# A change to a kernel

A Trainium2 kernel in raw Bass. Each change is traced through the code before it is run; then its result is given, and at the end why.

## The inputs

From the reference program:

~~~python
D_MODEL = 1024
BATCH = 1
SEQ = 1024
DEPTH = 2
CHUNK = 64
HEAD_DIM = 64
N_HEADS_A = 8
N_HEADS_B = 8
D_A = N_HEADS_A * HEAD_DIM
D_B = N_HEADS_B * HEAD_DIM
D_MIX = D_A + D_B
IN_COLS = 2 * D_A + 3 * D_B
GMLP_BLOCK = 128
ATT_LEFT_CHUNKS = 8
ATT_BAND = (ATT_LEFT_CHUNKS + 1) * CHUNK
REL_CLIP = 128
N_REL = 2 * REL_CLIP + 1
CONV_WIDTH = 31
D_CONV = D_MODEL
D_FF = ((-(-8 * D_MODEL // 3)) + 255) // 256 * 256
N_EVEN = (DEPTH + 1) // 2
N_ODD = DEPTH // 2
EPS = 1e-6
NEG_INF = -1e30
kernel_name = "hybrid_gmlp_relattn_conformerconv_encoder"
_drawn_inputs = setup_inputs
def setup_inputs(seed: int = 0) -> dict:
    key = jax.random.key(seed)
    ks = jax.random.split(key, 24)
    f32 = jnp.float32
    nrm = lambda k, shape, scale: jax.random.normal(k, shape, f32) * scale
    return {
        "x": nrm(ks[0], (BATCH, SEQ, D_MODEL), 1.0),
        "w_in": nrm(ks[1], (N_EVEN, D_MODEL, IN_COLS), D_MODEL ** -0.5),
        "w_out": nrm(ks[2], (N_EVEN, D_MIX, D_MODEL), D_MIX ** -0.5),
        "a_ln_g": 1.0 + nrm(ks[3], (N_EVEN, D_A), 0.05),
        "a_ln_b": nrm(ks[4], (N_EVEN, D_A), 0.02),
        "a_ws": nrm(ks[5], (N_EVEN, N_HEADS_A, GMLP_BLOCK, GMLP_BLOCK), GMLP_BLOCK ** -0.5),
        "a_bs": 1.0 + nrm(ks[6], (N_EVEN, N_HEADS_A, GMLP_BLOCK), 0.1),
        "b_rel": nrm(ks[7], (N_EVEN, N_HEADS_B, N_REL), 0.2),
        "c_w1": nrm(ks[8], (N_ODD, D_MODEL, 2 * D_CONV), D_MODEL ** -0.5),
        "c_b1": nrm(ks[9], (N_ODD, 2 * D_CONV), 0.02),
        "c_dw": nrm(ks[10], (N_ODD, CONV_WIDTH, D_CONV), CONV_WIDTH ** -0.5),
        "c_bdw": nrm(ks[11], (N_ODD, D_CONV), 0.02),
        "c_ln_g": 1.0 + nrm(ks[12], (N_ODD, D_CONV), 0.05),
        "c_ln_b": nrm(ks[13], (N_ODD, D_CONV), 0.02),
        "c_w2": nrm(ks[14], (N_ODD, D_CONV, D_MODEL), D_CONV ** -0.5),
        "c_b2": nrm(ks[15], (N_ODD, D_MODEL), 0.02),
        "g_mix": 1.0 + nrm(ks[16], (DEPTH, D_MODEL), 0.05),
        "g_ffn": 1.0 + nrm(ks[17], (DEPTH, D_MODEL), 0.05),
        "f_wg": nrm(ks[18], (DEPTH, D_MODEL, D_FF), D_MODEL ** -0.5),
        "f_wu": nrm(ks[19], (DEPTH, D_MODEL, D_FF), D_MODEL ** -0.5),
        "f_wd": nrm(ks[20], (DEPTH, D_FF, D_MODEL), D_FF ** -0.5),
        "g_final": 1.0 + nrm(ks[21], (D_MODEL,), 0.05),
    }
def setup_inputs(seed=0):
    import zlib
    import numpy as np
    out = dict(_drawn_inputs(seed))
    spreads = {}
    factors = {'a_ln_g': 2.973,
     'a_ln_b': 7.28,
     'b_rel': 4.524,
     'c_b1': 5.29,
     'c_bdw': 3.173,
     'c_ln_b': 6.085,
     'c_b2': 3.855,
     'c_ln_g': 2.754}
    for name, (base, spread) in spreads.items():
        noise = np.random.default_rng([zlib.crc32(name.encode()), seed]).standard_normal(out[name].shape)
        drawn = base * np.exp(spread * noise) if base else spread * noise
        out[name] = __import__('jax').numpy.asarray(drawn.astype(out[name].dtype))
    for name, factor in factors.items():
        out[name] = (out[name] * factor).astype(out[name].dtype)
    return out
~~~

## The kernel

This version passes the check below. Parts that the changes do not touch are left out, as marked.

~~~python
from contextlib import ExitStack
import concourse.bass as bass
from concourse import mybir
F32 = mybir.dt.float32
F32R = mybir.dt.float32r
ALU = mybir.AluOpType
ACT = mybir.ActivationFunctionType
AX = mybir.AxisListType
P = 128
T = 1024
D = 1024
NT = D // P
HALF = 512
HEADS = 8
HD = 64
D_FF = 2816
FT = D_FF // P
GROUPS = (8, 8, 6)
CONV_W = 31
PAD = CONV_W - 1
POOL_TAPS = (0, 8) + (10,) * (NT - 3) + (7,)
PE_TAPS = (0,) * (NT - 2) + (12, 10)
EPS = 1e-6
NEG = -1e30
QUAD = 4
PAIR = 2
BAND = 640
SKEW = 256
EXT = 384
PROBS = 4
UNITS = 16
AHEAD = 4
FILL = (4, 4, 4, 4, 4, 4, 3, 3, 2) + (0,) * 7
HALF_ENDS = (1, 3, 5, 8)
DMA_RING = 1024
SBUF_FREE = DMA_RING + 128
IN_CHUNKS = 20
PRE_CHUNKS = 14
COLS = {}
# ... lines 40 to 44 left out
N_COLS = _at
def build(nc, x, w_in, w_out, w_ws, b_bs, ln_g, ln_b, rel_ext, rel_far, per_channel, w_c1, w_c2, w_gu, w_dn, out):
    ctx = ExitStack()
    with ctx:
        K = 1024
        X0, PH, PL, RAW, WH, WL, RS, CON, ARENA = (SBUF_FREE + n for n in (
            0, 32 * K, 64 * K, 96 * K, 112 * K, 120 * K, 128 * K, 132 * K, 132 * K + 3328))
        QH, QL, TMP = ARENA, ARENA + 32 * K, ARENA + 64 * K
        def at(name, shape, offset, dt=F32):
            return nc.alloc_sbuf_tensor_at(name, shape, dt, offset=offset)
# ... lines 55 to 64 left out
        ones = at("ones", [P, P], CON + 1536)
        ident = at("ident", [P, P], CON + 2048)
        small = at("small", [P, 64], CON + 2560)
        eps = small[:, 0:1]
        far = small[:, 1:9]
        assert N_COLS * 4 <= 1536
        au = at("au", [P, 8, T], QH)
        vb_tok = at("vb_tok", [P, 8, 512], QH)
        vb = at("vb", [P, 4, T], QL)
        va_tok = at("va_tok", [P, 8, 512], QL + 16 * K)
        ws = at("ws", [P, HEADS, P], TMP)
        lng = at("lng", [P, 512], TMP + 4 * K)
        lnb = at("lnb", [P, 512], TMP + 6 * K)
        bsb = at("bsb", [P, 4, P], TMP + 8 * K)
        skew = at("skew", [P, HEADS, SKEW], TMP)
        q_fix = at("q_fix", [P, T], QL + 16 * K)
        k_fix = at("k_fix", [P, T], QL + 20 * K)
        v_fix = at("v_fix", [P, 8, P], QL + 24 * K)
        q_next = at("q_next", [P, T], QL + 28 * K)
        k_next = at("k_next", [P, T], QL + 12 * K)
        yb = at("yb", [P, 3, T], QL)
        probs_t = at("probs_t", [P, BAND], TMP + 20 * K)
        skew_fix = at("skew_fix", [P, 2, SKEW], TMP + 8 * K)
        probs = at("probs", [P, PROBS, BAND], TMP + 10 * K)
        sumsq = at("sumsq", [P, T], TMP + 10 * K)
        square = at("square", [P, T], TMP + 14 * K)
        gate = at("gate", [P, T], TMP)
        up = at("up", [P, T], TMP + 4 * K)
        act = at("act", [P, T], TMP + 18 * K)
        z_pad = [at(f"z_pad{n}", [P, T + PAD], PH + 4352 * n) for n in range(2)]
        pool_sum = [at(f"pool_sum{n}", [P, T], PH + (9 + 4 * n) * K) for n in range(2)]
        scaled = [at(f"scaled{n}", [P, T], PH + (17 + 4 * n) * K) for n in range(3)]
        diagonals = at("diagonals", [P, 8, P], TMP + 14 * K)
        y = at("y", [P, NT, T], PL)
        centred_sq = at("centred_sq", [P, NT, T], PH)
        tap_diagonals = [at("tap_diagonals0", [P, 16, P], TMP + 10 * K), at("tap_diagonals1", [P, 16, P], RAW + 8 * K)]
        silus = (gate, up, act, sumsq)
        o_fin = at("o_fin", [P, NT, T], PH)
        ps = nc.alloc_psum_tensor("ps", [P, 8, HALF], F32)
        def pair(j):
            return ps[:, 2 * j:2 * j + 2, :].rearrange("p a n -> p (a n)")
        rel_rows = nc.dram_tensor("rel_rows", (P, HEADS * EXT), F32, kind="Internal").ap()
        def sem(name):
            return nc.alloc_semaphore(name)
# ... lines 109 to 113 left out
        gemm_done, evacuated = sem("gemm_done"), sem("evacuated")
# ... lines 115 to 117 left out
        gelu_done = sem("gelu_done")
        va_turned, va_copied, vb_turned, vb_copied = sem("va_turned"), sem("va_copied"), sem("vb_turned"), sem("vb_copied")
        ln_stats, ln_var_ready, ln_root, va_step = sem("ln_stats"), sem("ln_var_ready"), sem("ln_root"), sem("va_step")
        gates_done, gates_evacuated, ya_ready = sem("gates_done"), sem("gates_evacuated"), sem("ya_ready")
        mix_hi_ready, mix_ready, mix_last_ready = sem("mix_hi_ready"), sem("mix_ready"), sem("mix_last_ready")
        qk_fixed, v_fixed, skew_fixed, yb_taken = sem("qk_fixed"), sem("v_fixed"), sem("skew_fixed"), sem("yb_taken")
        half_done, half_taken = sem("half_done"), sem("half_taken")
        scores_done, near_biased, near_ready = sem("scores_done"), sem("near_biased"), sem("near_ready")
        shift_ready, exp_done, prob_step, probs_ready = sem("shift_ready"), sem("exp_done"), sem("prob_step"), sem("probs_ready")
        probs_turned, probs_t_ready, pv_done = sem("probs_turned"), sem("probs_t_ready"), sem("pv_done")
        yb_hi_ready, skew_masked, mask_set = sem("yb_hi_ready"), sem("skew_masked"), sem("mask_set")
        silu_done, product_ready, act_hi_ready, act_ready = sem("silu_done"), sem("product_ready"), sem("act_hi_ready"), sem("act_ready")
        sigmoid_done, tap_done, z_cleared = sem("sigmoid_done"), sem("tap_done"), sem("z_cleared")
        cln_sums, cln_centred, cln_added, cln_added_pool = sem("cln_sums"), sem("cln_centred"), sem("cln_added"), sem("cln_added_pool")
        cln_scaled, cln_silu, cln_step = sem("cln_scaled"), sem("cln_silu"), sem("cln_step")
        diagonals_set, pe_taps_done = sem("diagonals_set"), sem("pe_taps_done")
        z_ready, tap_scaled, tap_folded = sem("z_ready"), sem("tap_scaled"), sem("tap_folded")
        column_sums, column_root, column_step, rows_ready = sem("column_sums"), sem("column_root"), sem("column_step"), sem("rows_ready")
        s_hi_ready, s_even_ready, s_odd_ready = sem("s_hi_ready"), sem("s_even_ready"), sem("s_odd_ready")
        out_ready, out_stored = sem("out_ready"), sem("out_stored")
        def before(n, counts):
            return sum(counts[:n]) if type(n) is int else n * counts[2] + (sum(counts[:2]) - 2 * counts[2])
        def scaled_before(n):
            return before(n, POOL_TAPS)
        def folded_before(n):
            return before(n, [max(taps - 1, 0) for taps in POOL_TAPS])
        VE_TAPS = [CONV_W - a - b for a, b in zip(POOL_TAPS, PE_TAPS)]
        def taps_before(n):
            return before(n, [taps + 1 for taps in VE_TAPS])
        def conv_pairs(body, pe_like):
            body(0)
            with pe_like.Fori(1, NT // 2 - 1) as i:
                body(i)
            body(NT // 2 - 1)
        def keys(t):
            tiles = min(t + 1, 5)
            near = min(tiles, 2) * P
            return tiles, near, tiles * P - near
        START = 1
# ... lines 157 to 175 left out
        def _(sp):
            def load_pairs(c0, first, pairs, src):
                with sp.Fori(first, pairs) as r:
                    i = sp.snap(r)
                    for j in range(PAIR):
                        sp.wait_ge(w_lo_ready, i * PAIR + (c0 + j - 1))
                        s = src(i, j)
                        sp.dma_start(raw[:, j, 0:s.shape[-1]], s).then_inc(raw_loaded[j], 16)
# ... lines 184 to 193 left out
            for hh in range(2):
                sp.dma_start(bsb[64 * hh:64 * hh + 64, :, :],
                             bass.AP(tensor=b_bs.tensor, offset=hh * P, ap=[[0, HD], [2 * P, 4], [1, P]])).then_inc(tables_loaded, 16)
            sp.dma_start(far, bass.AP(tensor=rel_far.tensor, offset=0, ap=[[0, P], [1, HEADS]])).then_inc(tables_loaded, 16)
            sp.dma_start(rel_rows, bass.AP(tensor=rel_ext.tensor, offset=0, ap=[[0, P], [1, HEADS * EXT]])).then_inc(rel_spread, 16)
# ... lines 199 to 218 left out
        def _(pool):
            pool.memset(ones[:, :], 1.0).then_inc(consts_set, 1)
            pool.memset(eps, EPS).then_inc(eps_set, 1)
            pool.memset(ident[:, :], 0.0).then_inc(ident_set, 1)
            pool.wait_ge(ident_set, 1)
# ... lines 224 to 227 left out
            def low(c, s):
                pool.wait_ge(w_hi_ready, c + 1)
                pool.tensor_tensor(w_lo[:, s, :], raw[:, s, :], w_hi[:, s, :].bitcast(F32), ALU.subtract).then_inc(w_lo_ready, 1)
            def split_low(first, last):
                with pool.Fori(first, last) as i:
                    for j in range(PAIR):
                        low(i * PAIR + j, j)
            split_low(0, (IN_CHUNKS + 2) // PAIR)
            for n in range(NT - 1):
                pool.wait_ge(mix_hi_ready, n + 1)
                y = au[:, 4 + n, :] if n < 4 else yb[:, n - 4, :]
                pool.tensor_tensor(p_lo[:, n, :], y, p_hi[:, n, :].bitcast(F32), ALU.subtract).then_inc(mix_ready, 1)
            split_low((IN_CHUNKS + 2) // PAIR, (c_conv + 6) // PAIR)
            def conv_sums(i):
# ... lines 242 to 263 left out
            for n in range(1, NT, 2):
                pool.wait_ge(s_hi_ready, n + 1)
                pool.tensor_tensor(p_lo[:, n, :], silus[n % 4][:, :], p_hi[:, n, :].bitcast(F32), ALU.subtract).then_inc(s_odd_ready, 1)
            split_low((c_conv + 18) // PAIR, chunks // PAIR)
        @block.tensor
        def _(pe):
            def product(j, k, m_hi, m_lo, tiles, bank, halves=(0, 1)):
                hi, lo = (w[:, j % 2, k * P:(k + 1) * P] for w in (w_hi, w_lo))
                for n, (w, m) in enumerate(((hi, m_hi), (hi, m_lo), (lo, m_hi))):
                    for half in halves:
                        last = pe.matmul(ps[:, bank(half), :], w, m[:, k, half * HALF:(half + 1) * HALF],
                                         start=(k == 0 and n == 0), stop=(k == tiles - 1 and n == 2))
                return last
            def chunk(c, j, m_hi, m_lo, tiles, ready=None, free=None):
                pe.wait_ge(w_lo_ready, c + 1)
                if type(c) is not int or c >= QUAD:
                    pe.wait_ge(evacuated, c - 3)
                if free is not None:
                    pe.wait_ge(*free)
                for k in range(tiles):
                    if ready is not None:
                        pe.wait_ge(*ready(k))
                    last = product(j, k, m_hi, m_lo, tiles, lambda half: 2 * j + half)
                last.then_inc(gemm_done, 1)
            def quad(c, m_hi, m_lo, tiles, ready=None, free=None, stats=None):
                after = 1 if stats == 0 else 0
                for j in range(QUAD):
                    if j == 3 and stats is not None:
                        pe.wait_ge(root_ready, stats + 1)
                    chunk(c + j, j, m_hi, m_lo, tiles, ready if j == 0 else None, free(j) if free else None)
                    if j == after and stats is not None:
                        norm_stats(stats)
            def quads(c0, n, m_hi, m_lo, tiles, ready, stats=None):
                first = 0
                if stats is not None:
                    quad(c0, m_hi, m_lo, tiles, ready, stats=stats)
                    first = 1
                with pe.Fori(first, n) as i:
                    quad(i * QUAD + c0, m_hi, m_lo, tiles, ready)
            def norm_stats(k):
                pe.wait_ge(sum_added, 9 * (k + 1))
                for half in range(2):
                    last = pe.matmul(ps[:, 6 + half, :], ones[:, :], sumsq[:, half * HALF:(half + 1) * HALF], start=True, stop=True)
                last.then_inc(stats_done, 1)
            def h_of(k):
                return lambda t: (h_ready, NT * k + t + 1)
            def sum_columns(tile):
                for b in range(8):
                    last = pe.matmul(ps[:, 6, b:b + 1], tile[:, b * P:(b + 1) * P], ones[:, 0:1], start=True, stop=True)
                last.then_inc(column_sums, 1)
            def spread(r):
                for b in range(8):
                    pe.wait_ge(column_step, r * 9 + b + 2)
                    last = pe.matmul(ps[:, 4 + b // 4, (b % 4) * P:(b % 4 + 1) * P], ones[:, :], diagonals[:, b, :], start=True, stop=True)
                last.then_inc(rows_ready, 1)
# ... lines 319 to 323 left out
            pe.wait_ge(gelu_done, 4)
            pe.wait_ge(evacuated, 8)
            for b in range(8):
                for m in range(4):
# ... lines 328 to 332 left out
            for m in range(4):
                pe.wait_ge(evacuated, 9 + m)
                for b in range(8):
                    for hh in range(2):
# ... lines 337 to 340 left out
            for j in range(2):
                chunk(12 + j, j, p_hi, p_lo, NT, free=(gates_evacuated, j + 1))
            for n, b in enumerate((4, 5, 6, 7, 0, 1, 2, 3)):
                if n == 0:
                    pe.wait_ge(gates_evacuated, 4)
                elif n >= 4:
                    pe.wait_ge(evacuated, 13 + b // 2)
                for m in range(4):
                    last = pe.transpose(ps[:, b, m * P:(m + 1) * P], vb[:, m, b * P:(b + 1) * P], ident[:, :])
                last.then_inc(vb_turned, 1)
            pe.wait_ge(mask_set, 2)
            pe.wait_ge(vb_copied, 8)
            def scores(m, u):
                t, hh = u // 2, u % 2
                rows = slice(64 * hh, 64 * hh + 64)
                tiles, near, farther = keys(t)
                k0 = (t + 1 - tiles) * P
                if type(m) is not int or m > 0:
                    if u == 0:
                        pe.wait_ge(qk_fixed, m * 4 + 2)
                    if u == 6:
                        pe.wait_ge(qk_fixed, m * 4 + 4)
                if type(m) is not int or m * UNITS + u >= 2:
                    pe.wait_ge(exp_done, m * UNITS + (u - 1) + START)
                query = q_fix[rows, t * P:(t + 1) * P]
                if farther:
                    far_at = HALF - farther
                    pe.matmul(pair(hh)[:, far_at:HALF], query, k_fix[rows, k0:k0 + farther], start=True, stop=(t < 4))
                    if t >= 4:
                        pe.matmul(pair(hh)[:, far_at:far_at + 64], mask_row[:, :], ones[0:1, 0:64], start=False, stop=True)
                pe.matmul(pair(hh)[:, HALF:HALF + near], query, k_fix[rows, k0 + farther:k0 + farther + near],
                          start=True, stop=True).then_inc(scores_done, 1)
            def turn(m, u):
                pe.wait_ge(probs_ready, m * UNITS + (u + 1))
                pe.wait_ge(probs_t_ready, START + m * UNITS + u)
                for k in range(keys(u // 2)[0]):
                    last = pe.transpose(ps[:, 4 + k // 4, (k % 4) * P:(k % 4 + 1) * P], probs[:, u % PROBS, k * P:(k + 1) * P], ident[:, :])
                last.then_inc(probs_turned, 1)
            def values(m, u, final):
                t, hh = u // 2, u % 2
                tiles = keys(t)[0]
                b0 = t + 1 - tiles
                pe.wait_ge(probs_t_ready, START + m * UNITS + (u + 1))
                if u == 0:
                    pe.wait_ge(v_fixed, m * 2 + 1)
                if u == 6:
                    pe.wait_ge(v_fixed, m * 2 + 2)
                if hh == 0 and final and t >= 1:
                    pe.wait_ge(mix_last_ready, t)
                elif hh == 0:
# ... lines 391 to 427 left out
            for layer in range(2):
                if layer == 1:
                    def conv_chunk(c, j, ready=None):
                        pe.wait_ge(w_lo_ready, c + 1)
                        pe.wait_ge(evacuated, c - 1)
                        for k in range(NT):
                            if ready is not None:
                                pe.wait_ge(*ready(k))
                            last = product(j, k, q_hi, q_lo, NT, lambda half: 2 * j + half)
                        last.then_inc(gemm_done, 1)
                    def conv_total(n, first=False, last=False):
                        pe.wait_ge(tap_done, START + taps_before(n + 1))
                        for half in range(2):
                            step = pe.matmul(ps[:, half, :], ones[:, :], y[:, n, half * HALF:(half + 1) * HALF], start=first, stop=last)
                        if last:
                            step.then_inc(cln_sums, 1)
# ... lines 444 to 448 left out
                    def conv_step(i):
                        for e in range(2):
                            n = i * 2 + e
                            peeled = type(n) is int
                            if not peeled or n + 2 < NT:
                                conv_chunk(n * 2 + (c_conv + 4), 0)
                            if not peeled or n + 2 < NT:
                                conv_chunk(n * 2 + (c_conv + 5), 1)
                    conv_pairs(conv_step, pe)
                    def conv_taps(n, into):
                        e, taps = n % 2, PE_TAPS[n]
                        pe.wait_ge(evacuated, c_conv + 2 * (NT - 1) + into + 1)
                        pe.wait_ge(z_ready, START + n + 1)
                        pe.wait_ge(diagonals_set, sum(PE_TAPS[:n + 1]))
                        for k in range(taps):
                            for half in range(2):
                                at_z = VE_TAPS[n] + k + half * HALF
                                last = pe.matmul(ps[:, 2 * into + half, :], tap_diagonals[e][:, k, :], z_pad[e][:, at_z:at_z + HALF],
                                                 start=(k == 0), stop=(k == taps - 1))
                        last.then_inc(pe_taps_done, 1)
                    conv_taps(NT - 2, 0)
                    conv_taps(NT - 1, 1)
                    pe.wait_ge(tap_done, START + taps_before(NT - 2) + 2)
                    pe.wait_ge(evacuated, c_proj)
                    for n in range(NT):
                        conv_total(n, first=n == 0, last=n == NT - 1)
# ... lines 475 to 488 left out
        def _(se):
            def apart():
                se.wait_ge(eps_set, 1)
            def split_ahead(c, j, read=None):
                s = j % PAIR
                if type(c) is int and c + 2 >= chunks:
                    return
                q = c + (2 - s)
                se.wait_ge(raw_loaded[s], q * 8 + 16)
                if type(c) is not int or c >= 0:
                    se.wait_ge(*(read or (gemm_done, c + 1)))
                se.activation(w_hi[:, s, :], raw[:, s, :], ACT.Copy).then_inc(w_hi_ready, 1)
            def quads(c0, n, work=None, tail=False):
                def body(i, c):
                    for j in range(QUAD):
                        split_ahead(c + j, j)
                        if work is not None:
                            work(i, j, c + j)
                with se.Fori(0, n - 1 if tail else n) as i:
                    body(i, i * QUAD + c0)
                if tail:
                    body(n - 1, (n - 1) * QUAD + c0)
            def prepare(k, n, gain, hi, split=True, square_too=True):
                if not square_too:
                    se.activation(hi[:, n, :], xt[:, n, :], ACT.Copy, scale=gain).then_inc(h_hi_ready, 1)
                    return
                se.wait_ge(sum_added, n + (9 * k + 1))
                if type(n) is not int:
                    apart()
                if split:
                    se.activation(hi[:, n, :], xt[:, n, :], ACT.Copy, scale=gain).then_inc(h_hi_ready, 1)
                se.activation(square[:, :], xt[:, n, :], ACT.Square).then_inc(squared, 1)
            def root_of_columns(r):
                se.wait_ge(column_sums, r + 1)
                se.activation(small[:, 32:40], ps[:, 6, 0:8], ACT.Sqrt, bias=eps, scale=1.0 / D).then_inc(column_root, 1)
            def root(k):
                se.wait_ge(stats_done, k + 1)
                se.activation(rstd[:, :], pair(3), ACT.Sqrt, bias=eps, scale=1.0 / D).then_inc(root_ready, 1)
            def gain(name, n):
                return chan[:, bass.ds(n + COLS[name], 1)]
            se.sem_inc(exp_done, START)
            se.sem_inc(probs_t_ready, START)
            split_ahead(-2, 0)
            se.wait_ge(chan_loaded, 16)
            for n in range(NT):
                se.wait_ge(x_loaded[n], 16)
                prepare(0, n, gain("g_mix", n), p_hi, square_too=False)
                if n == 3:
                    split_ahead(-1, 1)
# ... lines 538 to 547 left out
            def gelu(i, j, c):
                se.wait_ge(evacuated, c + 1)
                tile = au[:, i * QUAD + j, :]
                apart()
                se.activation(tile, tile, ACT.Gelu_apprx_tanh).then_inc(gelu_done, 1)
# ... lines 553 to 571 left out
            def exps(m, u):
                tiles, near, farther = keys(u // 2)
                s = 40 + 8 * (u % 2)
                se.wait_ge(probs_turned, m * UNITS + (u + 1))
                se.wait_ge(shift_ready, m * UNITS + (u + 1))
                se.activation(probs[:, u % PROBS, 0:tiles * P], pair(u % 2)[:, HALF - farther:HALF + near], ACT.Exp,
                              bias=small[:, s + 2:s + 3], accum_out=small[:, s + 3:s + 4]).then_inc(exp_done, 1)
            def copy_turned(m, u):
                n = keys(u // 2)[0] * P
                se.wait_ge(probs_turned, m * UNITS + (u + 1 + PROBS))
                se.wait_ge(pv_done, START + m * UNITS + u)
                se.activation(probs_t[:, 0:n], pair(2)[:, 0:n], ACT.Copy).then_inc(probs_t_ready, 1)
            def y_high(t):
                se.wait_ge(pv_done, START + 3 * UNITS + (2 * t + 2))
                se.activation(p_hi[:, 7, t * P:(t + 1) * P], ps[:, 6, 0:P], ACT.Copy).then_inc(yb_hi_ready, 1)
# ... lines 587 to 612 left out
            heads(3, True)
            def down(k, name, hi):
                def work(i, j, c):
                    se.wait_ge(evacuated, c + 1)
                    n = i * QUAD + j
                    prepare(k, n, gain(name, n + (8 if name == "g_mix" or k == 3 else 0)), hi, split=k < 4)
                return work
            quads(c_out, 2, down(1, "g_ffn", q_hi))
            for layer in range(2):
                if layer == 1:
                    root(2)
                    def sigmoid(n):
                        se.wait_ge(evacuated, n * 2 + (c_conv + 2))
                        se.wait_ge(z_ready, START + n)
                        if type(n) is not int:
                            apart()
                        se.activation(act[:, :], up[:, :], ACT.Sigmoid, bias=gain("c_b1", n + 8)).then_inc(sigmoid_done, 1)
# ... lines 630 to 689 left out
                for n, (c_up, c_dn, g, f0) in enumerate(ffn_at[layer]):
                    base = FT * layer + f0
                    def inner(i, j, c):
                        f = i * 2 + (base + j // 2)
                        if j % 2 == 0:
                            se.wait_ge(evacuated, c + 1)
                            se.wait_ge(product_ready, START + f)
                            se.activation(act[:, :], gate[:, :], ACT.Silu).then_inc(silu_done, 1)
                        else:
                            se.wait_ge(product_ready, START + f + 1)
                            apart()
                            se.activation(p_hi[:, i * 2 + j // 2, :], up[:, :], ACT.Copy).then_inc(act_hi_ready, 1)
# ... lines 702 to 707 left out
        def _(ve):
            def evacuate(c, j, dst, factor=None):
                ve.wait_ge(gemm_done, c + 1)
                if factor is None:
                    ve.tensor_tensor(dst, pair(j), rstd[:, :], ALU.mult).then_inc(evacuated, 1)
                else:
                    ve.scalar_tensor_tensor(out=dst, in0=pair(j), scalar=factor, in1=rstd[:, :], op0=ALU.mult, op1=ALU.mult
                                            ).then_inc(evacuated, 1)
            def quads(c0, n, work):
                with ve.Fori(0, n) as i:
                    for j in range(QUAD):
                        work(i, j, i * QUAD + (c0 + j))
            def clear_sum(k):
                if k:
                    ve.wait_ge(stats_done, k)
                ve.memset(sumsq[:, :], 0.0).then_inc(sum_added, 1)
            def low_part(k, n, gain, hi, lo):
                ve.wait_ge(h_hi_ready, n + (NT * k + 1))
                ve.scalar_tensor_tensor(out=lo[:, n, :], in0=xt[:, n, :], scalar=gain, in1=hi[:, n, :].bitcast(F32),
                                        op0=ALU.mult, op1=ALU.subtract).then_inc(h_ready, 1)
            def add_square(k, n):
                ve.wait_ge(squared, n + (NT * k + 1))
                ve.wait_ge(sum_added, n + (9 * k + 1))
                added = rstd if k == 0 and n % 2 else square
                ve.tensor_tensor(sumsq[:, :], sumsq[:, :], added[:, :], ALU.add).then_inc(sum_added, 1)
            def invert(k):
                ve.wait_ge(root_ready, k + 1)
                ve.reciprocal(rstd[:, :], rstd[:, :]).then_inc(rstd_ready, 1)
                ve.wait_ge(rstd_ready, k + 1)
            def invert_columns(r):
                ve.wait_ge(column_root, r + 1)
                ve.reciprocal(small[:, 32:40], small[:, 32:40]).then_inc(column_step, 1)
                ve.wait_ge(column_step, r * 9 + 1)
                for b in range(8):
                    ve.tensor_scalar(diagonals[:, b, :], ident[:, :], small[:, 32 + b:33 + b], None, ALU.mult).then_inc(column_step, 1)
                ve.wait_ge(rows_ready, r + 1)
            def gain(name, n):
                return chan[:, bass.ds(n + COLS[name], 1)]
            for counted in (product_ready, act_ready, tap_done, z_ready):
                ve.sem_inc(counted, START)
            ve.sem_inc(yb_taken, START)
            ve.sem_inc(half_taken, START)
            ve.sem_inc(qk_fixed, 4)
            clear_sum(0)
            ve.wait_ge(chan_loaded, 16)
            for n in range(NT):
                ve.wait_ge(x_loaded[n], 16)
                low_part(0, n, gain("g_mix", n), p_hi, p_lo)
            for n in range(NT):
                add_square(0, n)
            ve.wait_ge(tables_loaded, 16 * 6)
            ve.memset(ws[64:P, :, 0:64], 0.0).then_inc(ws_masked, 1)
            invert(0)
            quads(0, 2, lambda i, j, c: evacuate(c, j, au[:, i * QUAD + j, :]))
            for b in range(8):
                ve.wait_ge(va_copied, b + 1)
                ve.bn_stats(square[:, 6 * b:6 * b + 6], va_tok[:, b, :]).then_inc(ln_stats, 1)
            ve.wait_ge(ln_stats, 8)
            for b in range(8):
                ve.bn_aggr(small[:, 16 + 2 * b:18 + 2 * b], square[:, 6 * b:6 * b + 6]).then_inc(ln_stats, 1)
            ve.wait_ge(ln_root, 1)
            ve.reciprocal(small[:, 32:40], small[:, 32:40]).then_inc(ln_var_ready, 1)
            ve.wait_ge(ln_var_ready, 1)
            ve.wait_ge(ln_stats, 16)
            for b in range(8):
                ve.tensor_scalar(va_tok[:, b, :], va_tok[:, b, :], small[:, 16 + 2 * b:17 + 2 * b], small[:, 32 + b:33 + b],
                                 ALU.subtract, ALU.mult).then_inc(va_step, 1)
            ve.wait_ge(va_step, 8)
            for b in range(8):
                ve.tensor_tensor(va_tok[:, b, :], va_tok[:, b, :], lng[:, :], ALU.mult).then_inc(va_step, 1)
            ve.wait_ge(va_step, 16)
            for b in range(8):
                ve.tensor_tensor(va_tok[:, b, :], va_tok[:, b, :], lnb[:, :], ALU.add).then_inc(va_step, 1)
            for j in range(QUAD):
                evacuate(8 + j, j, vb[:, j, :])
            for m in range(4):
                buf = (square, sumsq)[m % 2]
                ve.wait_ge(gates_done, m + 1)
                ve.tensor_tensor(buf[:, :].rearrange("p (b i) -> p b i", i=P), pair(m).rearrange("p (b i) -> p b i", i=P),
                                 bass.AP(tensor=bsb[:, m, :].tensor, offset=bsb[:, m, :].offset,
                                         ap=[list(bsb[:, m, :].ap[0]), [0, 8], [1, P]]), ALU.add).then_inc(gates_evacuated, 1)
                ve.wait_ge(gates_evacuated, m + 1)
                ve.wait_ge(gelu_done, 8)
                ve.tensor_tensor(au[:, 4 + m, :], buf[:, :], au[:, 4 + m, :], ALU.mult).then_inc(ya_ready, 1)
            evacuate(12, 0, q_fix[:, :], float(HD) ** -0.5)
            ve.wait_ge(skew_loaded, 16)
            ve.memset(skew[0:64, :, SKEW - 64:SKEW], NEG).then_inc(skew_masked, 1)
            ve.wait_ge(skew_masked, 1)
            ve.tensor_tensor(skew[:, :, :], skew[:, :, :], bass.AP(tensor=far.tensor, offset=far.offset,
                             ap=[list(far.ap[0]), [1, HEADS], [0, SKEW]]), ALU.subtract).then_inc(skew_masked, 1)
            ve.wait_ge(skew_masked, 2)
            ve.wait_ge(gates_evacuated, 4)
            ve.tensor_copy(skew_fix[:, :, :], skew[:, 0:2, :]).then_inc(skew_fixed, 1)
            evacuate(13, 1, k_fix[:, :])
            ve.wait_ge(skew_fixed, 1)
            def maxima(m, u):
                t, hh = u // 2, u % 2
                tiles, near, farther = keys(t)
                s = 40 + 8 * (u % 2)
                ve.wait_ge(scores_done, m * UNITS + (u + 1))
                scored = pair(hh)[:, HALF:HALF + near]
                biases = skew_fix[:, hh, SKEW - near:SKEW]
                if farther:
                    ve.tensor_reduce(small[:, s:s + 1], pair(hh)[:, HALF - farther:HALF], AX.X, ALU.max)
                    ve.tensor_tensor_reduce(scored, scored, biases, 1.0, NEG, ALU.add, ALU.max, small[:, s + 1:s + 2]
                                            ).then_inc(near_ready, 1)
                else:
                    ve.tensor_tensor(scored, scored, biases, ALU.add).then_inc(near_biased, 1)
                    ve.wait_ge(near_biased, m * 4 + (u + 1))
                    ve.tensor_reduce(small[:, s + 1:s + 2], scored, AX.X, ALU.max).then_inc(near_ready, 1)
            def shift(m, u):
                s = 40 + 8 * (u % 2)
                ve.wait_ge(near_ready, m * UNITS + (u + 1))
                if u >= 4:
                    ve.tensor_scalar(small[:, s + 2:s + 3], small[:, s:s + 1], small[:, s + 1:s + 2], -1.0, ALU.max, ALU.mult
                                     ).then_inc(shift_ready, 1)
                else:
                    ve.tensor_scalar(small[:, s + 2:s + 3], small[:, s + 1:s + 2], -1.0, None, ALU.mult).then_inc(shift_ready, 1)
            def invert_sum(m, u):
                s = 40 + 8 * (u % 2)
                ve.wait_ge(exp_done, START + m * UNITS + (u + 1))
                ve.reciprocal(small[:, s + 4:s + 5], small[:, s + 3:s + 4]).then_inc(prob_step, 1)
            def normalise(m, u):
                s = 40 + 8 * (u % 2)
                n = keys(u // 2)[0] * P
                ve.wait_ge(prob_step, m * UNITS + (u + 1))
                ve.tensor_scalar(probs[:, u % PROBS, 0:n], probs[:, u % PROBS, 0:n], small[:, s + 4:s + 5], None, ALU.mult
                                 ).then_inc(probs_ready, 1)
            def softmax(m, u, more=True):
                at_m, at_u = (m, u) if u < UNITS else (m + 1, u - UNITS)
                before = (m, u - 1) if u - 1 < UNITS else (m + 1, u - 1 - UNITS)
                if more:
                    maxima(at_m, at_u)
                if u >= 1:
                    invert_sum(*before)
                if more:
                    shift(at_m, at_u)
                if u >= 1:
                    normalise(*before)
            def copy_v(m, first, last):
                ve.tensor_copy(v_fix[:, first:last, :], vb_tok[:, first:last, bass.ds(m * P, P)] if type(m) is not int else
                               vb_tok[:, first:last, m * P:(m + 1) * P]).then_inc(v_fixed, 1)
            def heads(m, final):
                for s in range(UNITS):
                    u = s + AHEAD
                    if s % 2:
                        t = s // 2
                        cols = slice(t * P, (t + 1) * P)
                        if final:
                            ve.wait_ge(yb_hi_ready, t + 1)
                            ve.tensor_tensor(p_lo[:, 7, cols], ps[:, 6, 0:P], p_hi[:, 7, cols].bitcast(F32), ALU.subtract
                                             ).then_inc(mix_last_ready, 1)
                        else:
                            ve.wait_ge(pv_done, START + m * UNITS + (s + 1))
                            ve.tensor_scalar(yb[:, m, cols], ps[:, 6, 0:P], 1.0, None, ALU.mult).then_inc(yb_taken, 1)
                    if not final and s in HALF_ENDS:
                        n = HALF_ENDS.index(s)
                        cols = slice(n % 2 * HALF, (n % 2 + 1) * HALF)
                        ve.wait_ge(half_done, m * 4 + (n + 1))
                        if n == 0:
                            ve.wait_ge(qk_fixed, m * 4 + 4)
                        if n < 2:
                            ve.scalar_tensor_tensor(out=q_next[:, cols], in0=ps[:, 7, :], scalar=float(HD) ** -0.5, in1=rstd[:, cols],
                                                    op0=ALU.mult, op1=ALU.mult).then_inc(half_taken, 1)
                        else:
                            ve.tensor_tensor(k_next[:, cols], ps[:, 7, :], rstd[:, cols], ALU.mult).then_inc(half_taken, 1)
                    if u <= UNITS or not final:
                        softmax(m, u, not final or u < UNITS)
                    if final:
                        continue
                    if s == 10:
                        ve.wait_ge(half_taken, START + m * 4 + 4)
                        ve.wait_ge(scores_done, m * UNITS + 14)
                        ve.tensor_copy(q_fix[:, 0:7 * P], q_next[:, 0:7 * P]).then_inc(qk_fixed, 1)
                        ve.tensor_copy(k_fix[:, 0:3 * P], k_next[:, 0:3 * P]).then_inc(qk_fixed, 1)
                    if s == 11:
                        ve.wait_ge(scores_done, m * UNITS + 16)
                        ve.tensor_copy(q_fix[:, 7 * P:T], q_next[:, 7 * P:T]).then_inc(qk_fixed, 1)
                        ve.tensor_copy(k_fix[:, 3 * P:T], k_next[:, 3 * P:T]).then_inc(qk_fixed, 1)
                        ve.wait_ge(near_ready, m * UNITS + 16)
                        ve.tensor_copy(skew_fix[:, :, :], skew[:, bass.ds(m * 2 + 2, 2), :]).then_inc(skew_fixed, 1)
                        ve.wait_ge(skew_fixed, m + 2)
                    if s == 14:
                        ve.wait_ge(pv_done, START + m * UNITS + 14)
                        copy_v(m + 1, 0, 3)
                    if s == 15:
                        ve.wait_ge(pv_done, START + m * UNITS + 16)
                        copy_v(m + 1, 3, 8)
            for u in range(AHEAD):
                softmax(0, u)
                if u == 1:
                    ve.wait_ge(vb_copied, 8)
                    copy_v(0, 0, 3)
                    copy_v(0, 3, 8)
            with ve.Fori(0, 3) as m:
                heads(m, False)
            heads(3, True)
            def down(k, name, bias=None):
                def work(i, j, c):
                    n = i * QUAD + j
                    ve.wait_ge(gemm_done, c + 1)
                    if bias is None:
                        ve.tensor_tensor(xt[:, n, :], pair(j), xt[:, n, :], ALU.add).then_inc(evacuated, 1)
                    else:
                        ve.scalar_tensor_tensor(out=xt[:, n, :], in0=pair(j), scalar=gain(bias, n), in1=xt[:, n, :],
                                                op0=ALU.add, op1=ALU.add).then_inc(evacuated, 1)
                    if k is not None:
                        ve.wait_ge(evacuated, c + 1)
                        if k < 4:
                            low_part(k, n, gain(name, n + (8 if name == "g_mix" or k == 3 else 0)), q_hi, q_lo)
# ... lines 918 to 922 left out
            for layer in range(2):
                if layer == 1:
# ... lines 925 to 928 left out
                    def make_z(n, parity):
                        ve.wait_ge(sigmoid_done, n + 1)
                        ve.scalar_tensor_tensor(out=z_pad[parity][:, PAD:PAD + T], in0=gate[:, :], scalar=gain("c_b1", n), in1=act[:, :],
                                                op0=ALU.add, op1=ALU.mult).then_inc(z_ready, 1)
                    def take(n, j, again=True):
                        if j == 0 and (type(n) is not int or n > 0):
                            ve.wait_ge(z_ready, START + n)
                        evacuate(n * 2 + (c_conv + j), j, (gate, up)[j][:, :])
# ... lines 937 to 939 left out
                    def conv_step(i):
                        for e in range(2):
# ... lines 942 to 953 left out
                            for k in range(taps):
                                weight = chan[:, bass.ds(n * CONV_W + (COLS["c_dw"] + k), 1)]
                                total, taken = sums[k % 2], z[:, k:k + T]
                                ve.wait_ge(tap_done, done + max(k - 1, 0))
                                if k == 0:
                                    ve.wait_ge(z_ready, START + n + 1)
# ... lines 960 to 975 left out
                                if k in ahead:
                                    ahead[k]()
                            ve.wait_ge(tap_done, done + taps)
                            ve.tensor_tensor(y[:, n, :], sums[0], y[:, n, :], ALU.add).then_inc(tap_done, 1)
                            if not peeled or n + 2 < NT:
                                ve.wait_ge(tap_done, done + taps)
                                make_z(n + 2, e)
                    conv_pairs(conv_step, ve)
# ... lines 984 to 987 left out
                    for n, (into, tile) in enumerate(((4, 5), (6, 7), (4, 6), (4, 0))):
                        ve.wait_ge(cln_step, max(tile, into) + 1)
                        if n >= 2:
                            ve.wait_ge(cln_added, n)
# ... lines 992 to 996 left out
                    def conv_low(n):
                        ve.wait_ge(s_hi_ready, n + 1)
                        ve.tensor_tensor(p_lo[:, n, :], silus[n % 4][:, :], p_hi[:, n, :].bitcast(F32), ALU.subtract).then_inc(s_even_ready, 1)
                    for n in range(NT):
                        if n >= 3 and n % 2:
# ... lines 1002 to 1004 left out
                        elif n >= 4:
                            ve.wait_ge(s_even_ready, (n - 4) // 2 + 1)
                        ve.tensor_tensor(silus[n % 4][:, :], y[:, n, :], pair(2), ALU.mult).then_inc(cln_scaled, 1)
                    conv_low(NT - 2)
                    ve.wait_ge(s_odd_ready, NT // 2)
# ... lines 1010 to 1014 left out
                for n, (c_up, c_dn, g, f0) in enumerate(ffn_at[layer]):
                    base = FT * layer + f0
                    def inner(i, j, c):
# ... lines 1018 to 1023 left out
                        ve.wait_ge(silu_done, f + 1)
                        ve.wait_ge(evacuated, c + 1)
                        ve.tensor_tensor(up[:, :], up[:, :], act[:, :], ALU.mult).then_inc(product_ready, 1)
                        ve.wait_ge(act_hi_ready, f + 1)
                        k = i * 2 + j // 2
                        ve.tensor_tensor(p_lo[:, k, :], up[:, :], p_hi[:, k, :].bitcast(F32), ALU.subtract).then_inc(act_ready, 1)
                    quads(c_up, 2 * g // QUAD, inner)
                    last = n == len(GROUPS) - 1
# ... lines 1032 to 1036 left out
def kernel(x, w_in, w_out, a_ln_g, a_ln_b, a_ws, a_bs, b_rel, c_w1, c_b1, c_dw, c_bdw, c_ln_g, c_ln_b, c_w2, c_b2,
# ... lines 1038 to 1042 left out
    def by_chunk(w):
        w = np.asarray(w)
        k, n = w.shape
        return w.reshape(k // P, P, n // P, P).transpose(2, 1, 0, 3).reshape(n // P, P, k)
    def by_partition(v):
        v = np.asarray(v)
        return v.reshape(-1, P).T
# ... lines 1050 to 1073 left out
    args = {k: nc.dram_tensor(f"in_{k}", v.shape, mb.dt.from_np(v.dtype), kind="ExternalInput").ap() for k, v in arrays.items()}
    args["out"] = nc.dram_tensor("out", (NT, P, T), mb.dt.float32, kind="ExternalOutput").ap()
# ... lines 1076 to 1079 left out
~~~

## The check

Each version is built for the chip and then run in the instruction-level simulator with its race detector on. The run must end, and the outputs must be finite and agree with the reference within bounds. A version can fail by a data race, a semaphore race, a deadlock, NaN or inf, wrong values, a read of memory that it has not written, or a refusal by the build. The simulator fills memory that was never written with NaN and refuses most reads of bytes that still belong to an earlier tile. The race detector takes semaphore waits and drains, with what follows from them, as order. Queue order serves between TensorE's matmuls and transposes, except in the row-tile case below; on another engine it does not order a compute instruction's write after an earlier compute instruction's read, whatever the distance. It also counts as data races, when nothing orders them, two engines on one PSUM bank and 32-partition quadrant, reads included; two matmuls from different row tiles of one tiling mode into one bank and quadrant; and two Pool instructions in which different Q7 cores both read or both write the same 16 partitions, the cores being counted from each operand's start partition. A wait on an engine's compute instruction covers its earlier compute instructions. Most reads of SBUF or PSUM bytes last written under another tensor's name are refused, padding included.

## Change 1, to the kernel above

~~~diff
--- before.py
+++ after.py
@@ -77,9 +77,12 @@
         lnb = at("lnb", [P, 512], TMP + 6 * K)
         bsb = at("bsb", [P, 4, P], TMP + 8 * K)
         skew = at("skew", [P, HEADS, SKEW], TMP)
-        q_fix = at("q_fix", [P, T], QL + 16 * K)
-        k_fix = at("k_fix", [P, T], QL + 20 * K)
+        q_fix_hi = at("q_fix_hi", [P, T], QL + 16 * K, F32R)
+        k_fix_hi = at("k_fix_hi", [P, T], QL + 20 * K, F32R)
+        q_fix_lo = at("q_fix_lo", [P, T], RAW + 8 * K, F32R)
+        k_fix_lo = at("k_fix_lo", [P, T], RAW + 12 * K, F32R)
         v_fix = at("v_fix", [P, 8, P], QL + 24 * K)
+        k_first = at("k_first", [P, T], QL + 24 * K)
         q_next = at("q_next", [P, T], QL + 28 * K)
         k_next = at("k_next", [P, T], QL + 12 * K)
         yb = at("yb", [P, 3, T], QL)
@@ -132,6 +135,7 @@
         cln_scaled, cln_silu, cln_step = sem("cln_scaled"), sem("cln_silu"), sem("cln_step")
         diagonals_set, pe_taps_done = sem("diagonals_set"), sem("pe_taps_done")
         z_ready, tap_scaled, tap_folded = sem("z_ready"), sem("tap_scaled"), sem("tap_folded")
+        table_loaded = sem("table_loaded")
         column_sums, column_root, column_step, rows_ready = sem("column_sums"), sem("column_root"), sem("column_step"), sem("rows_ready")
         s_hi_ready, s_even_ready, s_odd_ready = sem("s_hi_ready"), sem("s_even_ready"), sem("s_odd_ready")
         out_ready, out_stored = sem("out_ready"), sem("out_stored")
@@ -355,21 +359,23 @@
                 rows = slice(64 * hh, 64 * hh + 64)
                 tiles, near, farther = keys(t)
                 k0 = (t + 1 - tiles) * P
-                if type(m) is not int or m > 0:
-                    if u == 0:
-                        pe.wait_ge(qk_fixed, m * 4 + 2)
-                    if u == 6:
-                        pe.wait_ge(qk_fixed, m * 4 + 4)
+                if u == 0:
+                    pe.wait_ge(qk_fixed, m * 8 + 4)
+                if u == 6:
+                    pe.wait_ge(qk_fixed, m * 8 + 8)
                 if type(m) is not int or m * UNITS + u >= 2:
                     pe.wait_ge(exp_done, m * UNITS + (u - 1) + START)
-                query = q_fix[rows, t * P:(t + 1) * P]
+                def score(into, at_key, n, done):
+                    passes = ((q_fix_hi, k_fix_hi), (q_fix_hi, k_fix_lo), (q_fix_lo, k_fix_hi))
+                    for p, (q, k) in enumerate(passes):
+                        last = pe.matmul(into, q[rows, t * P:(t + 1) * P], k[rows, at_key:at_key + n], start=(p == 0), stop=(p == 2 and done))
+                    return last
                 if farther:
                     far_at = HALF - farther
-                    pe.matmul(pair(hh)[:, far_at:HALF], query, k_fix[rows, k0:k0 + farther], start=True, stop=(t < 4))
+                    score(pair(hh)[:, far_at:HALF], k0, farther, t < 4)
                     if t >= 4:
                         pe.matmul(pair(hh)[:, far_at:far_at + 64], mask_row[:, :], ones[0:1, 0:64], start=False, stop=True)
-                pe.matmul(pair(hh)[:, HALF:HALF + near], query, k_fix[rows, k0 + farther:k0 + farther + near],
-                          start=True, stop=True).then_inc(scores_done, 1)
+                score(pair(hh)[:, HALF:HALF + near], k0 + farther, near, True).then_inc(scores_done, 1)
             def turn(m, u):
                 pe.wait_ge(probs_ready, m * UNITS + (u + 1))
                 pe.wait_ge(probs_t_ready, START + m * UNITS + u)
@@ -519,6 +525,7 @@
                     se.activation(hi[:, n, :], xt[:, n, :], ACT.Copy, scale=gain).then_inc(h_hi_ready, 1)
                 se.activation(square[:, :], xt[:, n, :], ACT.Square).then_inc(squared, 1)
             def root_of_columns(r):
+                se.activation(small[:, 10:11], eps, ACT.Sqrt).then_inc(table_loaded, 1)
                 se.wait_ge(column_sums, r + 1)
                 se.activation(small[:, 32:40], ps[:, 6, 0:8], ACT.Sqrt, bias=eps, scale=1.0 / D).then_inc(column_root, 1)
             def root(k):
@@ -747,7 +754,6 @@
                 ve.sem_inc(counted, START)
             ve.sem_inc(yb_taken, START)
             ve.sem_inc(half_taken, START)
-            ve.sem_inc(qk_fixed, 4)
             clear_sum(0)
             ve.wait_ge(chan_loaded, 16)
             for n in range(NT):
@@ -789,7 +795,7 @@
                 ve.wait_ge(gates_evacuated, m + 1)
                 ve.wait_ge(gelu_done, 8)
                 ve.tensor_tensor(au[:, 4 + m, :], buf[:, :], au[:, 4 + m, :], ALU.mult).then_inc(ya_ready, 1)
-            evacuate(12, 0, q_fix[:, :], float(HD) ** -0.5)
+            evacuate(12, 0, q_next[:, :], float(HD) ** -0.5)
             ve.wait_ge(skew_loaded, 16)
             ve.memset(skew[0:64, :, SKEW - 64:SKEW], NEG).then_inc(skew_masked, 1)
             ve.wait_ge(skew_masked, 1)
@@ -798,7 +804,18 @@
             ve.wait_ge(skew_masked, 2)
             ve.wait_ge(gates_evacuated, 4)
             ve.tensor_copy(skew_fix[:, :, :], skew[:, 0:2, :]).then_inc(skew_fixed, 1)
-            evacuate(13, 1, k_fix[:, :])
+            def split_qk(columns, before, k_whole):
+                pairs = ((q_fix_hi, q_fix_lo, q_next, columns[0]), (k_fix_hi, k_fix_lo, k_whole, columns[1]))
+                for hi, _, whole, (a, b) in pairs:
+                    ve.tensor_copy(hi[:, a:b], whole[:, a:b]).then_inc(qk_fixed, 1)
+                for n, (hi, lo, whole, (a, b)) in enumerate(pairs):
+                    ve.wait_ge(qk_fixed, before + (n + 1))
+                    ve.tensor_tensor(lo[:, a:b], whole[:, a:b], hi[:, a:b].bitcast(F32), ALU.subtract).then_inc(qk_fixed, 1)
+            FIRST, REST = ((0, 7 * P), (0, 3 * P)), ((7 * P, T), (3 * P, T))
+            evacuate(13, 1, k_first[:, :])
+            ve.wait_ge(evacuated, 14)
+            split_qk(FIRST, 0, k_first)
+            split_qk(REST, 4, k_first)
             ve.wait_ge(skew_fixed, 1)
             def maxima(m, u):
                 t, hh = u // 2, u % 2
@@ -865,7 +882,7 @@
                         cols = slice(n % 2 * HALF, (n % 2 + 1) * HALF)
                         ve.wait_ge(half_done, m * 4 + (n + 1))
                         if n == 0:
-                            ve.wait_ge(qk_fixed, m * 4 + 4)
+                            ve.wait_ge(qk_fixed, m * 8 + 8)
                         if n < 2:
                             ve.scalar_tensor_tensor(out=q_next[:, cols], in0=ps[:, 7, :], scalar=float(HD) ** -0.5, in1=rstd[:, cols],
                                                     op0=ALU.mult, op1=ALU.mult).then_inc(half_taken, 1)
@@ -878,12 +895,10 @@
                     if s == 10:
                         ve.wait_ge(half_taken, START + m * 4 + 4)
                         ve.wait_ge(scores_done, m * UNITS + 14)
-                        ve.tensor_copy(q_fix[:, 0:7 * P], q_next[:, 0:7 * P]).then_inc(qk_fixed, 1)
-                        ve.tensor_copy(k_fix[:, 0:3 * P], k_next[:, 0:3 * P]).then_inc(qk_fixed, 1)
+                        split_qk(FIRST, m * 8 + 8, k_next)
                     if s == 11:
                         ve.wait_ge(scores_done, m * UNITS + 16)
-                        ve.tensor_copy(q_fix[:, 7 * P:T], q_next[:, 7 * P:T]).then_inc(qk_fixed, 1)
-                        ve.tensor_copy(k_fix[:, 3 * P:T], k_next[:, 3 * P:T]).then_inc(qk_fixed, 1)
+                        split_qk(REST, m * 8 + 12, k_next)
                         ve.wait_ge(near_ready, m * UNITS + 16)
                         ve.tensor_copy(skew_fix[:, :, :], skew[:, bass.ds(m * 2 + 2, 2), :]).then_inc(skew_fixed, 1)
                         ve.wait_ge(skew_fixed, m + 2)
@@ -897,6 +912,7 @@
                 softmax(0, u)
                 if u == 1:
                     ve.wait_ge(vb_copied, 8)
+                    ve.wait_ge(qk_fixed, 8)
                     copy_v(0, 0, 3)
                     copy_v(0, 3, 8)
             with ve.Fori(0, 3) as m:
~~~

### Trace

1. Hunks in order.
   - Buffers: `q_fix`/`k_fix` become `q_fix_hi`/`k_fix_hi` (F32R, same offsets). `q_fix_lo`/`k_fix_lo` are new at RAW+8K and RAW+12K. `k_first` is new at QL+24K, over `v_fix`.
   - New semaphore `table_loaded`.
   - `scores`: waits `m*8+4` and `m*8+8` on `qk_fixed`, now for every m; each score is three F32R matmuls, banks 2hh and 2hh+1.
   - `root_of_columns`: an extra Sqrt of `eps` into `small[:, 10:11]`.
   - Vector: `sem_inc(qk_fixed, 4)` removed; chunk 12 goes to `q_next`, chunk 13 to `k_first`; `split_qk` added at the start and at s == 10 and s == 11.
   - The `n == 0` wait becomes `m*8+8`; `copy_v(0, ...)` gains a wait for 8.

2. Addresses. `raw` is indexed `[:, j, ...]` with j < 2, and `activation(w_hi[:, s, :], raw[:, s, :])` pairs it with `w_hi`, two slots of 1024 fp32 in the 8 KiB from WH to WL. So `raw` uses RAW..RAW+8K. The new low halves take RAW+8K..RAW+16K, and RAW+16K is WH. The other printed owner is `tap_diagonals1` at RAW+8K, used in layer 1. The declarations in lines 55 to 64 are not shown; that of `mask_row`, in another gap, is unseen too, and CON has 512 bytes left after `small` (2816 to 3328), which is its natural place. No overlap appears in the printed lines.

3. Is the old content of QL+16K..32K finished when chunk 12 is evacuated into `q_next` (QL+28K, which is `va_tok` b = 6, 7)? `evacuate(12, ...)` waits `gemm_done` 13. The PE issues chunk 12 after the gate matmuls, and a wait on an engine's compute instruction covers its earlier compute instructions. The gate matmuls are the last readers of `va_tok`, and the vector engine has also waited `gates_done` 4. `k_first` (b = 4, 5) and `q_fix_hi`/`k_fix_hi` (b = 0..3) follow that same wait. `vb` ends at QL+16K, so the pending transposes of `vb` are untouched.

4. First split. `ve.wait_ge(evacuated, 14)` makes `q_next` and `k_first` complete before they are read. `split_qk(FIRST, 0, k_first)`: copies bring `qk_fixed` to 1 and 2; the q subtraction waits 1, the k subtraction waits 2; the count ends at 4. REST with before = 4: copies 5 and 6, waits 5 and 6, ending at 8. Column ranges are q 0:896 then 896:1024, k 0:384 then 384:1024, so all 1024 columns of all four tensors are written before `scores` needs them. Each subtraction reads only the `hi` range whose copy its wait covers.

5. Does the PE for m = 0 block for ever now that it waits? `scores(0, 0)` waits 4. The vector engine reaches 8 using only `gemm_done` 14, `skew_loaded`, its own `skew_masked`, and `gates_evacuated`. The PE issues chunk 13 before any score, and its own transposes need `evacuated` 13 and 14, both raised before the splits. No split waits on `vb_copied` or on scores. Progress is free. u < 6 means t <= 2: q columns below 384 and k columns below 384, within FIRST. u = 6 waits 8.

6. Removed `sem_inc(qk_fixed, 4)`: it stood in for the first fill. The new count reaches 8 by real work before the loop. Loop m = 0: FIRST with before 8 runs 9, 10, waits 9 and 10, ends at 12; REST with before 12 ends at 16. `scores(1, 0)` waits 12 and u = 6 waits 16. Loop m = 1: before 16 and 20, ending at 24; the PE for m = 2 waits 20 and 24. Loop m = 2 ends at 32; the PE for m = 3 waits 28 and 32. All agree. The vector engine is the only printed incrementer.

7. Overwriting the split operands while scores still read them. At s == 10 the wait is `scores_done` m*16+14, so u = 0..13 are done, with t <= 6. What remains, t = 7, reads q at 896:1024 and keys from tile 3 (384) on. FIRST writes q 0:896 and k 0:384. The increment sits on the last near matmul, which follows the far ones and all three passes. At s == 11 the wait for 16 frees the rest. The low tensors have the same ranges, so the same waits serve.

8. Overwriting `q_next` and `k_next` while a split reads them. At s == 1, `ve.wait_ge(qk_fixed, m * 8 + 8)` holds the first write of `q_next`. For m = 0 that is 8, the last subtraction of the opening split; for m = 1 it is 16, and that also covers the reads of `k_next`, whose writes come at s = 5 and 8. In the loop, `half_taken` START + m*4 + 4 makes both whole before s == 10 reads them.

9. `v_fix` over `k_first`. The first `copy_v` comes at u == 1, after the added `ve.wait_ge(qk_fixed, 8)`. The eighth increment is the subtraction that reads `k_first` 384:1024, and earlier reads are covered too. The two copies write all eight 128-column blocks under the name `v_fix`, and `values` waits `v_fixed` before reading. `k_first` is never read afterwards. The queue alone would not have ordered these writes; the wait is there.

10. PSUM flags. Far: pass 0 has start, passes 1 and 2 add, stop on pass 2 only for t < 4; for t >= 4 the mask matmul adds to far_at:far_at+64 with start False. The bits are set by the same columns' pass 0, so it accumulates. Near lies in the next bank with its own start, so its clearing cannot touch the far group: the Trainium skill puts the cleared region at the one 2 KiB bank containing the output. For hh = 1 the scores use partitions 64..127 and the mask partition 0. That difference of row tiles existed in the version that passed, with the same shapes, 64 rows against 1, hence a different tiling mode; the added passes share the score's own row tile.

11. Operand legality and values. Both matmul operands are F32R in every pass, as in `product`. The high part is written by a vector copy into an F32R tensor, the low part by `tensor_tensor` with `bitcast(F32)` of the high part, the form `p_lo` already uses. If the copy rounds, hi*hi + hi*lo + lo*hi leaves only the tiny lo*lo term, as in the GEMMs. The Trainium skill does not say how a vector copy rounds to float32r; writing through the output dtype is the same mechanism as the scalar copy into `w_hi`. A small doubt remains here.

12. Sqrt preload. `eps` is `small[:, 0:1]`, set under `eps_set`; the scalar engine has called `apart()` in `gelu` long before. Column 10 is outside far (1:9), the statistics (16:32), roots (32:40) and softmax scratch (40 and up). `table_loaded` is never waited on. If the function is called twice, the second write follows waits on work that depends on the first `column_root`, which lies after the first write. The result is not read by any printed line.

13. `tap_diagonals1` later overwrites RAW+8K..16K. Its writer is in a left-out line. It serves the layer 1 convolution, after the attention outputs passed through `mix_last_ready`, the output GEMM and the first feed-forward, so the score reads lie far behind it in the chain of waits.

14. Weighing: counts, ranges and overlays all agree. The riskiest new access is the write of `v_fix` over `k_first`, closed by `ve.wait_ge(qk_fixed, 8)`. What is left is the unseen declarations near RAW+8K and the float32r rounding of the vector copy. The forecast is that the version passes.

Verdict before the run: it passes the check (chance of passing: 83 in 100).

### Result

The version passed the check.

## Why change 1 passed

A near version failed with a data race:

~~~text
RaceCondition: Single-core race (core 0)
WRITE(k_next_77) without proper synchronization with prior op READ(vb_64) which is PE instruction #774, but this WRITE is only synchronized with PE instructions through #770.
Prior Instruction I-1816 :  PE Matmult out=[dt.float32@ps_set+2432:[[4096, 128], [1, 128]]] in=[dt.float32@ident_60_set:[[128, 128], [1, 128]], dt.float32@vb_64_set+3584:[[4096, 128], [1, 128]]] start_tensor_calc=True stop_tensor_calc=True is_transpose=True tile_size=(128, 128) tile_position=(0, 0)  update:S[vb_turned]++1
[cut]
~~~

From that version to this one (the hunks that bear on the fault; one other is left out):

~~~diff
--- before.py
+++ after.py
@@ -83,4 +83,5 @@
         k_fix_lo = at("k_fix_lo", [P, T], RAW + 12 * K, F32R)
         v_fix = at("v_fix", [P, 8, P], QL + 24 * K)
+        k_first = at("k_first", [P, T], QL + 24 * K)
         q_next = at("q_next", [P, T], QL + 28 * K)
         k_next = at("k_next", [P, T], QL + 12 * K)
@@ -804,6 +805,6 @@
             ve.wait_ge(gates_evacuated, 4)
             ve.tensor_copy(skew_fix[:, :, :], skew[:, 0:2, :]).then_inc(skew_fixed, 1)
-            def split_qk(columns, before=0):
-                pairs = ((q_fix_hi, q_fix_lo, q_next, columns[0]), (k_fix_hi, k_fix_lo, k_next, columns[1]))
+            def split_qk(columns, before, k_whole):
+                pairs = ((q_fix_hi, q_fix_lo, q_next, columns[0]), (k_fix_hi, k_fix_lo, k_whole, columns[1]))
                 for hi, _, whole, (a, b) in pairs:
                     ve.tensor_copy(hi[:, a:b], whole[:, a:b]).then_inc(qk_fixed, 1)
@@ -812,8 +813,8 @@
                     ve.tensor_tensor(lo[:, a:b], whole[:, a:b], hi[:, a:b].bitcast(F32), ALU.subtract).then_inc(qk_fixed, 1)
             FIRST, REST = ((0, 7 * P), (0, 3 * P)), ((7 * P, T), (3 * P, T))
-            evacuate(13, 1, k_next[:, :])
+            evacuate(13, 1, k_first[:, :])
             ve.wait_ge(evacuated, 14)
-            split_qk(FIRST)
-            split_qk(REST, 4)
+            split_qk(FIRST, 0, k_first)
+            split_qk(REST, 4, k_first)
             ve.wait_ge(skew_fixed, 1)
             def maxima(m, u):
@@ -912,4 +913,5 @@
                 if u == 1:
                     ve.wait_ge(vb_copied, 8)
+                    ve.wait_ge(qk_fixed, 8)
                     copy_v(0, 0, 3)
                     copy_v(0, 3, 8)
~~~

The easiest place to break is the buffer for the first whole k. Chunk 13 is evacuated after `ve.wait_ge(gemm_done, c + 1)`, that is 14, which covers the PE only through chunk 13. The PE then issues the transposes of `vb`. `vb` fills QL to QL+16K, so `vb[:, 3, :]` is exactly the 4 KiB of `k_next` at QL+12K.

The near version wrote `evacuate(13, 1, k_next[:, :])`. Its message names a PE read at `vb_64_set+3584`, output `ps_set+2432`: 3·1024+4·128 and 4·512+3·128, so m = 3, b = 4. It is the fourth transpose, #774; the write was ordered through #770, likely chunk 13's last matmul.

`evacuate(13, 1, k_first[:, :])` moves the write to QL+24K, the bytes of `va_tok` b = 4 and 5, whose gate readers precede chunk 12 and lie behind `gates_done` 4. `k_next` is first written at s == 5, after `ve.wait_ge(vb_copied, 8)`.

`k_first` shares bytes with `v_fix`; `ve.wait_ge(qk_fixed, 8)` orders `copy_v` after the last subtraction that reads it. Dropping that wait is not run. The deciding rule comes from the check and the message: a wait covers the PE only up to the increment it waits for, here chunk 13, and the transposes come later.

On a chip. No chip run of this version is shown, and a pass in the simulator leaves that open.

The trace in hindsight. The forecast was right. Step 3 decided it: `k_first` lies in finished `va_tok` bytes and `vb` ends at QL+16K; step 9 closed the overlay with `v_fix`.

Step 5 is false in "using only `gemm_done` 14, `skew_loaded`, its own `skew_masked`, and `gates_evacuated`": the vector engine also waits `evacuated` 14 and `qk_fixed` 1, 2, 5 and 6, all raised by itself, so progress holds.

Step 8 never set `k_next` against `vb[:, 3, :]`, the overlap that broke the near version.

Step 3's gate-matmul reads, step 2's place for `mask_row`, step 10's shape of it and step 13's writer rested on left-out lines. The pass settles, for the simulator, the RAW+8K space and the float32r rounding.

To carry over. When an evacuation is redirected into a reused buffer, list every PE reader of those bytes and check that each precedes the matmul whose increment the evacuation waits for, or is otherwise covered, as by another wait. Do the same for the next owner of the new bytes, with a wait that covers the last read.
